# A change to a kernel

A Trainium2 kernel in Tile for eight cores. Each change is traced through the code before it is run; then its result is given, and at the end why.

## The inputs

From the reference program:

~~~python
D_MODEL = 1024
BATCH = 1
SEQ = 256
DEPTH = 2
HEAD_DIM = 64
ROPE_THETA = 10000.0
EPS = 1e-6
NEG = -1e30
TINY = 1e-30
FORCE_SCORE = 1e9
DIL_PAIRS = ((128, 1), (512, 4), (2048, 16))
N_DIL = 3
A_HEADS_PER_GROUP = 8
A_HEADS = N_DIL * A_HEADS_PER_GROUP
A_BLOCK = 128
A_OUT = A_HEADS_PER_GROUP * HEAD_DIM
B_Q_HEADS = 8
B_KV_HEADS = 2
B_GQA = B_Q_HEADS // B_KV_HEADS
CMP_LEN = 32
CMP_STRIDE = 16
CMP_HIDDEN = 256
SEL_LEN = 64
N_SELECT = 16
WIN = 512
B_BLOCK = 128
B_OUT = B_Q_HEADS * HEAD_DIM
D_FF = 2816
CONV_W = 3
A_QKV = 3 * A_HEADS * HEAD_DIM
B_QD = B_Q_HEADS * HEAD_DIM
B_KV = 3 * 2 * B_KV_HEADS * HEAD_DIM
B_GATE = 3 * B_Q_HEADS
MERGE = 2 * D_MODEL
N_IN = A_QKV + B_QD + B_KV + B_GATE + MERGE
IN_SPLITS = (A_QKV, A_QKV + B_QD, A_QKV + B_QD + B_KV, A_QKV + B_QD + B_KV + B_GATE)
kernel_name = 'hybrid_dilated_nsa_convffn'
_drawn_inputs = setup_float32
def setup_float32(seed: int = 0) -> dict:
    key = jax.random.key(0)
    ks = jax.random.split(key, 18)
    def nrm(k, shape, fan):
        return jax.random.normal(k, shape, jnp.float32) * fan ** -0.5
    def gain(k, shape):
        return 1.0 + 0.01 * jax.random.normal(k, shape, jnp.float32)
    return {
        'x': jax.random.normal(ks[0], (BATCH, SEQ, D_MODEL), jnp.float32),
        'norm_mix_g': gain(ks[1], (DEPTH, D_MODEL)),
        'w_in': nrm(ks[2], (DEPTH, D_MODEL, N_IN), D_MODEL),
        'a_q_g': gain(ks[3], (DEPTH, HEAD_DIM)),
        'a_k_g': gain(ks[4], (DEPTH, HEAD_DIM)),
        'b_q_g': gain(ks[5], (DEPTH, HEAD_DIM)),
        'b_k_g': gain(ks[6], (DEPTH, 3, HEAD_DIM)),
        'cmp_pos': 0.02 * jax.random.normal(ks[7], (DEPTH, 2, CMP_LEN, HEAD_DIM), jnp.float32),
        'cmp_w1': nrm(ks[8], (DEPTH, 2, CMP_LEN * HEAD_DIM, CMP_HIDDEN), CMP_LEN * HEAD_DIM),
        'cmp_w2': nrm(ks[9], (DEPTH, 2, CMP_HIDDEN, HEAD_DIM), CMP_HIDDEN),
        'w_proj_a': nrm(ks[10], (DEPTH, A_OUT, D_MODEL), A_OUT),
        'w_proj_b': nrm(ks[11], (DEPTH, B_OUT, D_MODEL), B_OUT),
        'w_out': nrm(ks[12], (DEPTH, D_MODEL, D_MODEL), D_MODEL),
        'norm_ffn_g': gain(ks[13], (DEPTH, D_MODEL)),
        'w_up': nrm(ks[14], (DEPTH, D_MODEL, 2 * D_FF), D_MODEL),
        'conv_w': nrm(ks[15], (DEPTH, CONV_W, D_FF), CONV_W),
        'conv_b': 0.01 * jax.random.normal(ks[16], (DEPTH, D_FF), jnp.float32),
        'w_down': nrm(ks[17], (DEPTH, D_FF, D_MODEL), D_FF),
    }
def setup_float32(seed=0):
    import zlib
    import numpy as np
    out = dict(_drawn_inputs(seed))
    spreads = {}
    factors = {'norm_mix_g': 8.0,
     'a_q_g': 8.0,
     'a_k_g': 8.0,
     'b_q_g': 8.0,
     'b_k_g': 8.0,
     'cmp_pos': 8.0,
     'norm_ffn_g': 5.255,
     'conv_b': 7.788}
    for name, (base, spread) in spreads.items():
        noise = np.random.default_rng([zlib.crc32(name.encode()), seed]).standard_normal(out[name].shape)
        drawn = base * np.exp(spread * noise) if base else spread * noise
        out[name] = __import__('jax').numpy.asarray(drawn.astype(out[name].dtype))
    for name, factor in factors.items():
        out[name] = (out[name] * factor).astype(out[name].dtype)
    return out
def setup_inputs():
    return {k: jnp.asarray(v).astype(jnp.bfloat16) for k, v in setup_float32(0).items()}
~~~

## The kernel

This version passes the check below. Parts that the changes do not touch are left out, as marked.

~~~python
import numpy as np
import concourse.bass as bass
from concourse import mybir
BF = mybir.dt.bfloat16
HF = mybir.dt.float16
F32 = mybir.dt.float32
I32 = mybir.dt.int32
ALU = mybir.AluOpType
ACTF = mybir.ActivationFunctionType
AX = mybir.AxisListType
ALL8 = ("core_a", "core_b", "hbm")
GROUPS = [list(range(8))]
NEG = -1e30
EPS = 1e-6
def input_shard_spec():
    return {
        "cmp_w1": (None, None, None, ALL8),
        "w_proj_a": (None, None, ALL8),
        "w_proj_b": (None, None, ALL8),
        "w_out": (None, None, ALL8),
        "conv_w": (None, None, ALL8),
        "conv_b": (None, ALL8),
        "w_down": (None, ALL8, None),
    }
def _host_tables():
    half = 32
    inv = (10000.0 ** (-np.arange(half, dtype=np.float32) / half)).astype(np.float32)
    def tabs(pos):
        ang = pos.astype(np.float32)[:, None] * inv[None, :]
        c, s = np.cos(ang), np.sin(ang)
        return np.concatenate([c, c], 1), np.concatenate([-s, s], 1)
    c, s = tabs(np.arange(256))
    rope = np.stack([c, s], 1).reshape(2, 128, 2, 64).transpose(1, 0, 2, 3)
    cc, sc = tabs(np.arange(15) * 16 + 31)
    ropec = np.stack([cc, sc], 1)
    q = np.arange(256)
    d = q[:, None] - q[None, :]
    causal = d >= 0
    ms = [causal & (d <= 128), causal & (d % 4 == 0), causal & (d % 16 == 0), causal]
    add = [np.where(m, 0.0, NEG).astype(np.float32) for m in ms]
    qm = np.zeros((128, 4, 384), np.float32)
    km = np.zeros((128, 4, 384), np.float32)
    for i, a in enumerate(add):
        qm[:, i, 0:128] = a[0:128, 0:128]
        qm[:, i, 128:384] = a[128:256, :]
        km[:, i, 0:256] = a[:, 0:128].T
        km[:, i, 256:384] = a[128:256, 128:256].T
    vc = (np.arange(15) * 16 + 31)[None, :] <= q[:, None]
    ac = np.where(vc, 0.0, NEG).astype(np.float32)
    cq = np.zeros((128, 2, 16), np.float32)
    cq[:, 0, :15] = ac[:128]
    cq[:, 1, :15] = ac[128:]
    ck = np.zeros((128, 256), np.float32)
    ck[:15] = ac.T
    valid = (q >= 31).astype(np.float32).reshape(2, 128).T
    return rope, ropec, qm, km, cq, ck, valid
def kernel(tc, ins, outs):
    import ml_dtypes
    nc = tc.nc
    pid = nc.partition_id()
    hv = pid // 4
    V, A, P, T, SP = nc.vector, nc.scalar, nc.gpsimd, nc.tensor, nc.sync
    rope_np, ropec_np, qm_np, km_np, cq_np, ck_np, valid_np = _host_tables()
    bfc = lambda a: np.ascontiguousarray(a.astype(ml_dtypes.bfloat16))
    f32c = lambda a: np.ascontiguousarray(a.astype(np.float32))
    d_rope = nc.inline_tensor(f32c(rope_np), name="c_rope")
    d_ropec = nc.inline_tensor(f32c(ropec_np), name="c_ropec")
    d_qm = nc.inline_tensor(bfc(qm_np), name="c_qm")
# ... lines 69 to 82 left out
    e2[4:, 1] = 1.0
    d_e2 = nc.inline_tensor(f32c(e2), name="c_e2")
    x_in, out = ins["x"], outs[0]
    w_in = ins["w_in"]
# ... lines 87 to 90 left out
    ):
        def ps(shape, dt=F32):
            return psp.tile(shape, dt, tag="ps", name="ps")
        def W(shape, dt, name, bufs=1):
            return wk.tile(shape, dt, tag=name, name=name, bufs=bufs)
        def C(shape, dt, name):
            return cst.tile(shape, dt, name=name)
        idb = C([128, 128], BF, "idb")
# ... lines 99 to 102 left out
        xnat = wk.tile([128, 2, 1024], BF, tag="cr", name="xnat")
# ... lines 104 to 113 left out
        V.memset(warm_src[:], 0.0)
        A.activation(dummy[:], dummy[:], ACTF.Exp)
        SP.dma_start(out=idb[:], in_=d_idb[:])
        SP.dma_start(out=R1[:16, :], in_=ins["norm_mix_g"][:, :].rearrange("l (k p) -> (l k) p", p=128))
        for b in range(2):
            SP.dma_start(out=xnat[:, b, :], in_=xsrc[:, b, :])
        Wqk = C([128, 8, 9, 64], BF, "Wqk")
        Wv = C([128, 8, 320], BF, "Wv")
        Wc = C([128, 8, 2, 2, 64], BF, "Wc")
        W1 = C([128, 32, 64], BF, "W1")
        Wm = [C([128, 8, 2, 128], BF, f"Wm{l}") for l in range(2)]
        Wg = [C([128, 8, 24], BF, f"Wg{l}") for l in range(2)]
        W2 = [C([64, 8, 192], BF, f"W2{l}") for l in range(2)]
        Wp = [C([128, 8, 128], BF, f"Wp{l}") for l in range(2)]
        Wo = [C([128, 8, 128], BF, f"Wo{l}") for l in range(2)]
        Wu = [C([128, 8, 2, 352], BF, f"Wu{l}") for l in range(2)]
        Wd = [C([128, 3, 1024], BF, f"Wd{l}") for l in range(2)]
        posn = [C([32, 2, 64], BF, f"posn{l}") for l in range(2)]
        def wrows(l, c0, c1):
            return w_in[l].rearrange("(k p) c -> p k c", p=128)[:, :, c0:c1]
        def pick(l, base, n, idx):
            return wrows(l, base, base + 64 * n).rearrange("p k (h d) -> p k h d", d=64)[:, :, bass.ds(idx, 1), :].rearrange("p k h d -> p k (h d)")
        def load_q(l):
            for h, base in enumerate((0, 512, 1024, 4608)):
                SP.dma_start(out=Wqk[:, :, h, :], in_=pick(l, base, 8, pid))
        def load_k(l):
            SP.dma_start(out=Wg[l][:], in_=wrows(l, 5888, 5912))
            if l == 0:
                SP.dma_start(out=e8[:], in_=d_e8[bass.ds(pid, 1), :].rearrange("a b -> (a b)").partition_broadcast(128))
            for i, base in enumerate((1536, 2048, 2560)):
                SP.dma_start(out=Wqk[:, :, 4 + i, :], in_=pick(l, base, 8, pid))
            for i, base in enumerate((5376, 5632)):
                SP.dma_start(out=Wqk[:, :, 7 + i, :], in_=pick(l, base, 2, hv))
        def load_c(l):
            for j in range(2):
                for h in range(2):
                    SP.dma_start(out=Wc[:, :, h, j, :], in_=wrows(l, 5120 + 128 * j + 64 * h, 5184 + 128 * j + 64 * h))
            SP.dma_start(out=posn[l][:], in_=ins["cmp_pos"][l].rearrange("j p d -> p j d"))
            for j in range(2):
                SP.dma_start(out=W1[64 * j:64 * j + 64, :, 32 * j:32 * j + 32], in_=ins["cmp_w1"][l, j].rearrange("(p d) h -> d p h", d=64))
            for j in range(2):
                SP.dma_start(out=W2[l][32 * j:32 * j + 32, :, 64 * j:64 * j + 64], in_=ins["cmp_w2"][l, j].rearrange("(r p) d -> p r d", p=32))
        def load_v(l):
            for g in range(3):
                SP.dma_start(out=Wv[:, :, 64 * g:64 * g + 64], in_=pick(l, 3072 + 512 * g, 8, pid))
            for i, base in enumerate((5504, 5760)):
                SP.dma_start(out=Wv[:, :, 192 + 64 * i:256 + 64 * i], in_=pick(l, base, 2, hv))
        def load_m(l):
            for j in range(2):
                SP.dma_start(out=Wm[l][:, :, j, :], in_=wrows(l, 5912 + 1024 * j, 6936 + 1024 * j).rearrange("p k (c f) -> p k c f", f=128)[:, :, bass.ds(pid, 1), :].rearrange("p k c f -> p k (c f)"))
        def load_post(l):
            SP.dma_start(out=Wp[l][0:64], in_=ins["w_proj_a"][l].rearrange("(r p) c -> p r c", p=64))
            SP.dma_start(out=Wp[l][64:128], in_=ins["w_proj_b"][l].rearrange("(r p) c -> p r c", p=64))
            SP.dma_start(out=Wo[l][:], in_=ins["w_out"][l].rearrange("(r p) c -> p r c", p=128))
        def load_ffn(l):
            for j in range(2):
                SP.dma_start(out=Wu[l][:, :, j, :], in_=ins["w_up"][l].rearrange("(k p) (j c f) -> p k j c f", p=128, j=2, f=352)[:, :, j, bass.ds(pid, 1), :].rearrange("p k c f -> p k (c f)"))
            SP.dma_start(out=Wd[l][:, 0:2, :], in_=ins["w_down"][l, 0:256, :].rearrange("(m p) d -> p m d", p=128))
            SP.dma_start(out=Wd[l][0:96, 2, :], in_=ins["w_down"][l, 256:352, :])
        V.memset(W1[:], 0.0)
        for l in range(2):
            V.memset(W2[l][:], 0.0)
        V.memset(R2[:], 0.0)
        nT = C([128, 768], BF, "nT")
        nTc = C([128, 256], BF, "nTc")
        V.memset(nT[:], 0.0)
        qZ = C([128, 4, 256], HF, "qZ")
        qZl = C([128, 4, 256], HF, "qZl")
# ... lines 182 to 184 left out
        V.memset(nTc[:], 0.0)
        vv = C([128, 2, 5, 65], HF, "vv")
        vcm = C([128, 65], HF, "vcm")
        PT = C([128, 5, 256], HF, "PT")
        PT1 = C([128, 5, 128], HF, "PT1")
        PTc = C([128, 256], HF, "PTc")
        hs = C([64, 32], HF, "hs")
        gss = [C([128, 258], HF, f"gs{m}") for m in range(3)]
        V.memset(vv[:, :, :, 64:65], 1.0)
        V.memset(vcm[:], 0.0)
        V.memset(vcm[0:15, 64:65], 1.0)
        V.memset(PTc[:], 0.0)
        V.memset(hs[:], 0.0)
        for m in range(3):
            V.memset(gss[m][:, 0:2], 0.0)
        rope = C([128, 2, 2, 64], F32, "rope")
        gains = C([128, 12, 64], BF, "gains")
        SP.dma_start(out=rope[:], in_=d_rope[:])
        for i, nm in enumerate(("a_q_g", "a_k_g", "b_q_g")):
            SP.dma_start(out=gains[:, 2 * i:2 * i + 2, :], in_=ins[nm][:, :].flatten().partition_broadcast(128).rearrange("p (l d) -> p l d", l=2))
        SP.dma_start(out=gains[:, 6:12, :], in_=ins["b_k_g"][:, :, :].flatten().partition_broadcast(128).rearrange("p (c d) -> p c d", d=64))
        e8 = C([128, 8], BF, "e8")
        e2t = C([64, 2], F32, "e2t")
        load_q(0)
        load_k(0)
        SP.dma_start(out=idh[:], in_=d_idh[:])
        load_c(0)
        ropec = C([15, 2, 64], F32, "ropec")
        SP.dma_start(out=ropec[:], in_=d_ropec[:])
        load_v(0)
        SP.dma_start(out=e2t[:], in_=d_e2[bass.ds(pid, 1), :].rearrange("a b -> (a b)").partition_broadcast(64))
        qm = C([128, 4, 384], BF, "qm")
        km = C([128, 4, 384], BF, "km")
        cq = C([128, 2, 16], BF, "cq")
        ck = C([128, 256], BF, "ck")
        valid = C([128, 2], F32, "valid")
        ohc = C([128, 128], BF, "ohc")
        SP.dma_start(out=valid[:], in_=d_valid[:])
        SP.dma_start(out=qm[:], in_=d_qm[:])
        SP.dma_start(out=km[:], in_=d_km[:])
        SP.dma_start(out=cq[:], in_=d_cq[:])
        SP.dma_start(out=ck[:], in_=d_ck[:])
        SP.dma_start(out=ohc[:], in_=d_oh[:, 0, :])
        SP.dma_start(out=R1[16:32, :], in_=ins["norm_ffn_g"][:, :].rearrange("l (k p) -> (l k) p", p=128))
        xown_n = C([128, 2, 128], BF, "xown_n")
        SP.dma_start(out=xown_n[:], in_=xsrc[:, :, bass.ds(pid * 128, 128)])
        gown_n = C([32, 128], BF, "gown_n")
        V.memset(gown_n[:], 0.0)
        load_m(0)
        SP.dma_start(out=idf[:], in_=d_idf[:])
# ... lines 235 to 241 left out
        evO = [[C([128, 8, 128], HF, f"evO{b}") for b in range(2)]] * 2
        evM = [[C([128, 8, 128], HF, f"evM{b}") for b in range(2)]] * 2
        evX = [[C([128, 8, 128], HF, f"evX{l}{b}") for b in range(2)] for l in range(2)]
        evD = [[C([128, 8, 128], HF, f"evD{b}") for b in range(2)]] * 2
        evY = [C([128, 8, 128], HF, f"evY{b}") for b in range(2)]
        evZ = [C([128, 8, 128], BF, f"evZ{b}") for b in range(2)]
        evC = [C([64, 8, 32], HF, f"evC{l}") for l in range(2)]
        evS = [C([128, 8, 2], F32, f"evS{l}") for l in range(3)]
        def warm(n):
            wp_ = ps([128, 256])
            for _ in range(n):
                T.matmul(wp_[:], lhsT=warm_src[:, 0:128], rhs=warm_src[:], start=True, stop=True)
        def newton(vin, shape, nm, dt=F32, o=None):
            y = W(shape, F32, nm + "_y")
            t = W(shape, F32, nm + "_t")
            o = W(shape, dt, nm + "_o") if o is None else o
            V.tensor_scalar(y[:].bitcast(I32), vin[:].bitcast(I32), -0.5, float(0x5F3759DF), ALU.mult, ALU.add)
            for i in range(2):
                V.tensor_tensor(t[:], y[:], y[:], ALU.mult)
                V.scalar_tensor_tensor(t[:], t[:], -0.5, vin[:], ALU.mult, ALU.mult)
                V.scalar_tensor_tensor(y[:] if i == 0 else o[:], t[:], 1.5, y[:], ALU.add, ALU.mult)
            return o
        def diag(rstd):
            dg = W([128, 2, 128], HF, "dg")
            for b in range(2):
                V.tensor_scalar(dg[:, b, :], idh[:], rstd[:, b:b + 1], None, ALU.mult)
            return dg
        def bcast_rows(rstd, dg=None):
            if dg is None:
                dg = diag(rstd)
            pb = ps([128, 256])
            T.matmul(pb[:], lhsT=ones_h[:], rhs=dg[:].rearrange("p b c -> p (b c)"), start=True, stop=True)
            rB = W([128, 256], F32, "rB")
            A.copy(rB[:], pb[:])
            return rB
        def rstd_of(ss):
            ms = W([128, 2], F32, "ms", 2)
            rstd = W([128, 2], F32, "rstd", 2)
            V.tensor_scalar(ms[:], ss, 1.0 / 1024, EPS, ALU.mult, ALU.add)
            P.tensor_tensor(rstd[:], ms[:], mhalf[:, 0:2], ALU.pow)
            return ms, rstd
        def build_tabs(l):
            tab = W([128, 2, 2, 9, 64], F32 if l == 0 else HF, f"tab{l}")
            for h0, nh, gi in ((0, 3, 0), (3, 1, 2), (4, 3, 1), (7, 1, 4), (8, 1, 5)):
                g = gains[:, gsel(gi, l), :].unsqueeze(1)
                for b in range(2):
                    P.tensor_tensor(tab[:, 0, b, h0:h0 + nh, :], rope[:, b, 0, :].unsqueeze(1).to_broadcast([128, nh, 64]), g.to_broadcast([128, nh, 64]), ALU.mult)
                    for s in range(2):
                        P.tensor_tensor(tab[:, 1, b, h0:h0 + nh, 32 * s:32 * s + 32], rope[:, b, 1, 32 * s:32 * s + 32].unsqueeze(1).to_broadcast([128, nh, 32]), g[:, :, 32 * (1 - s):32 * (1 - s) + 32].to_broadcast([128, nh, 32]), ALU.mult)
            return tab
        def build_tabc(l):
            tabc = W([15, 2, 64], F32, f"tabc{l}")
            P.tensor_tensor(tabc[:, 0, :], ropec[:, 0, :], gains[0:15, gsel(3, l), :], ALU.mult)
            for s in range(2):
                P.tensor_tensor(tabc[:, 1, 32 * s:32 * s + 32], ropec[:, 1, 32 * s:32 * s + 32], gains[0:15, gsel(3, l), 32 * (1 - s):32 * (1 - s) + 32], ALU.mult)
            for s in range(2):
                P.tensor_copy(W2[l][0:32, :, 128 + 32 * s:160 + 32 * s], W2[l][0:32, :, 32 * (1 - s):32 * (1 - s) + 32])
            return tabc
        def load_late0():
            load_post(0)
            for m in range(3):
                n = 128 if m < 2 else 96
                SP.dma_start(out=R2[m * 8:m * 8 + 6, 0:n], in_=ins["conv_w"][:, :, 128 * m:128 * m + n].rearrange("l i f -> (l i) f"))
                SP.dma_start(out=R2[m * 8 + 6:m * 8 + 8, 0:n], in_=ins["conv_b"][:, 128 * m:128 * m + n])
            SP.dma_start(out=gown_n[0:2, :], in_=ins["norm_mix_g"][:, bass.ds(pid * 128, 128)])
            SP.dma_start(out=gown_n[2:4, :], in_=ins["norm_ffn_g"][:, bass.ds(pid * 128, 128)])
        def gsel(gi, l):
            return gi * 2 + l if gi < 3 else 6 + 3 * l + gi - 3
        def fold_gates(l):
            V.tensor_tensor(Wg[l][:].rearrange("p k (j c) -> p (k j) c", c=8), Wg[l][:].rearrange("p k (j c) -> p (k j) c", c=8), e8[:].unsqueeze(1).to_broadcast([128, 24, 8]), ALU.mult)
            wgs = W([128, 24], F32, "wgs")
            V.reduce_sum(wgs[:], Wg[l][:].rearrange("p k (j c) -> p (k j) c", c=8), axis=AX.X)
            w3 = wgs[:].rearrange("p (k j) -> p k j", j=3)
            V.tensor_copy(Wgt[:, :, 0:2], w3[:, :, 1:3])
            V.tensor_copy(Wgt[:, :, 2:3], w3[:, :, 0:1])
        with tc.manual_schedule(), tc.collective(
            replica_groups=GROUPS,
            shared_outs=[t[:] for t in evO[0] + evM[0] + evX[0] + evX[1] + evD[0] + evY + evZ + evC + evS],
            sems=26,
        ) as cc:
            sems = list(cc.sems)
            def send(dst, src, **kw):
                sem = sems.pop(0)
                inc = cc.remote_dma_broadcast_einops(dst[:], src[:], remote_sem=sem, **kw)
                return lambda: cc.wait_inc(sem, inc, acquire=[dst[:]])
            def xchg(dst, src, **kw):
                send(dst, src, **kw)()
            def send_stats(x, ev):
                sqo = W([128, 256], BF, "sqo")
                A.activation(sqo[:], x, ACTF.Square)
                sp_ = ps([128, 2])
                for b in range(2):
                    T.matmul(sp_[:, b:b + 1], lhsT=sqo[:, b * 128:(b + 1) * 128], rhs=ones_b[:], start=True, stop=True)
                sv = W([128, 2], F32, "sv")
                A.copy(sv[:], sp_[:])
                return send(ev, sv, repeat="R p f -> S p R f")
            def recv_stats(ev):
                ss = W([128, 2], F32, "ss")
                V.reduce_sum(ss[:], ev[:].rearrange("p r f -> p f r"), axis=AX.X)
                return rstd_of(ss[:])
            def pos_bias(l):
                pp = ps([128, 32], BF)
                T.transpose(pp[:], posn[l][:].rearrange("p j d -> p (j d)"), idb[0:32, 0:32])
                pos = W([128, 32], BF, "pos")
                A.copy(pos[:], pp[:])
                pbi = ps([64, 1])
                for p_ in range(32):
                    T.matmul(pbi[:], lhsT=W1[:, p_, :], rhs=pos[:, p_:p_ + 1], start=(p_ == 0), stop=(p_ == 31))
                bi = W([64, 1], F32, "bi", 2)
                A.copy(bi[:], pbi[:])
                return bi
            COLS = (0, 4, 2, 6, 7)
            LOW = -3.0e38
            tab = build_tabs(0)
            tabc = None
            bi = None
            x1g = None
            for l in range(2):
                hp = l == 0
                if hp:
                    pt = ps([128, 16], BF)
                    T.transpose(pt[:], R1[0:16, :], idb[0:16, 0:16])
                    V.tensor_copy(gv[:], pt[:])
                    hT = W([128, 8, 256], HF, "hT")
# ... lines 366 to 394 left out
                def tok(src, k, b):
                    return src[:, k, b * 128:(b + 1) * 128] if hp else evY[b][:, k, :]
                def mm_all(o, lhsT, k, last):
                    if hp:
                        T.matmul(o, lhsT=lhsT, rhs=hT[:, k, :], start=(k == 0), stop=last)
                    else:
                        for b in range(2):
                            T.matmul(o[:, b * 128:(b + 1) * 128], lhsT=lhsT, rhs=evY[b][:, k, :], start=(k == 0 and b == 0), stop=(last and b == 1))
# ... lines 403 to 408 left out
                    ql = W([128, 2, 9, 64], HF, "ql")
                else:
                    cr = W([128, 2, 9, 64], HF, "cr")
                    qh = W([128, 2, 9, 64], HF, "qh")
                    r16 = W([128, 2, 9, 64], HF, "ql")
                kT = W([128, 3, 256], HF, "kT")
                tC = W([128, 2, 256], HF, "tC")
                st = {}
                def proj(b, w):
                    h0, nh = 4 * w, 4 + w
                    raw[b, w] = ps([128, 256 + 64 * w])
                    n_ = 0
                    for ip in range(npass):
                        src = hT if ip == 0 else hL
                        for k in range(8):
                            T.matmul(raw[b, w][:], lhsT=tok(src, k, b), rhs=Wqk[:, k, h0:h0 + nh, :].rearrange("p h d -> p (h d)"), start=(n_ == 0), stop=(n_ == 8 * npass - 1))
                            n_ += 1
                def post(b, w):
                    h0, nh = 4 * w, 4 + w
                    r = raw[b, w][:].rearrange("p (h d) -> p h d", d=64)
                    s2 = W([128, 5, 64], F32 if hp else BF, "s2", 2)
                    A.activation(s2[:, 0:nh, :], r, ACTF.Square)
                    if not hp:
                        A.copy(r16[:, b, h0:h0 + nh, :], r)
                        r = r16[:, b, h0:h0 + nh, :]
                    V.reduce_sum(ssq[:, b, h0:h0 + nh], s2[:, 0:nh, :], axis=AX.X)
                    ta = W([128, 5, 64], F32 if hp else HF, "ta", 2)
                    tb = W([128, 5, 64], F32 if hp else HF, "tb", 2)
                    V.tensor_tensor(ta[:, 0:nh, :], r, tab[:, 0, b, h0:h0 + nh, :], ALU.mult)
                    for s in range(2):
                        V.tensor_tensor(tb[:, 0:nh, 32 * s:32 * s + 32], r[:, :, 32 * (1 - s):32 * (1 - s) + 32], tab[:, 1, b, h0:h0 + nh, 32 * s:32 * s + 32], ALU.mult)
                    (P if hp or b == 0 else V).tensor_tensor(cr[:, b, h0:h0 + nh, :], ta[:, 0:nh, :], tb[:, 0:nh, :], ALU.add)
                def cproj():
                    pc = ps([128, 2, 256])
                    for h in range(2):
                        for k in range(8):
                            mm_all(pc[:, h, :], Wc[:, k, h].rearrange("p j d -> p (j d)"), k, k == 7)
                    return pc
                def scale_c():
                    V.tensor_tensor(tC[:], pc[:], rB[:].unsqueeze(1).to_broadcast([128, 2, 256]), ALU.mult)
                def hidden(ph):
                    tCv = tC[:].rearrange("p h (b s) -> p h b s", s=16)
                    for p_ in range(32):
                        T.matmul(ph[:], lhsT=W1[:, p_, :], rhs=tCv[:, :, p_ // 16:p_ // 16 + 15, p_ % 16], start=(p_ == 0), stop=(p_ == 31))
                    return ph
                gg = W([128, 2, 4], F32, "gg")
                g0 = W([64, 30], F32, "g0")
                g1 = W([64, 30], F32, "g1")
                def gelu_a():
                    A.activation(g0[:], ph[:], ACTF.Square, bias=bi[:])
                    V.tensor_scalar(g1[:], ph[:], bi[:], None, ALU.add)
                    V.tensor_scalar(g0[:], g0[:], 0.044715, 1.0, ALU.mult, ALU.add)
                    V.tensor_tensor(g0[:], g0[:], g1[:], ALU.mult)
                    A.activation(g0[:], g0[:], ACTF.Tanh, scale=0.7978845608028654)
                    V.tensor_scalar(g1[:], g1[:], 0.5, None, ALU.mult)
                def gelu_b():
                    V.scalar_tensor_tensor(hs[:, 0:30], g0[:], 1.0, g1[:], ALU.add, ALU.mult)
                    rx = send(evC[l], hs, repeat="R p f -> S p R f")
                    P.memset(Wp[0][:, 0, 0:1] if l == 0 else Wu[1][:, 0, 0, 0:1], 0.0)
                    if l == 0:
                        load_late0()
                        load_ffn(0)
                        load_q(1)
                    else:
                        load_ffn(1)
                    return rx
                pvs_ = {}
                def vproj_mm(b, k0, k1):
                    if b not in pvs_:
                        pvs_[b] = ps([128, 323])
                    t = pvs_[b]
                    for k in range(k0, k1):
                        T.matmul(t[:, 0:320], lhsT=tok(hT, k, b), rhs=Wv[:, k, :], start=(k == 0), stop=False)
                        T.matmul(t[:, 320:323], lhsT=tok(hT, k, b), rhs=Wgt[:, k, :], start=False, stop=(k == 7))
                def vproj_out(b):
                    t = pvs_[b]
                    A.activation(vv[:, b, :, 0:64], t[:, 0:320].rearrange("p (h d) -> p h d", d=64), ACTF.Copy, scale=rstd[:, b:b + 1])
                    A.activation(gg[:, b, 1:4], t[:, 320:323], ACTF.Tanh, scale=hr[:, b:b + 1])
                V.memset(gg[:, :, 0:1], 1.0)
                rq = W([128, 2, 9], F32 if hp else HF, "rq")
                def ssq_eps(b):
                    V.tensor_scalar(ssq[:, b, :], ssq[:, b, :], 1.0 / 64, epm[:, b:b + 1], ALU.mult, ALU.add)
                def pow_rq(b):
                    P.tensor_tensor(rq[:, b, :], ssq[:, b, :], mhalf[:, 0:9], ALU.pow)
                order = ((0, 0), (1, 0), (0, 1), (1, 1)) if hp else ((0, 0), (0, 1), (1, 0), (1, 1))
                for i_, (b, w) in enumerate(order):
# ... lines 495 to 504 left out
                    if (b, w) == (0, 1):
                        ssq_eps(0)
                        pow_rq(0)
                rB = bcast_rows(rstd, dg)
                pc = cproj()
                if hp:
                    bi = pos_bias(0)
                ssq_eps(1)
                if not hp:
                    pow_rq(1)
                scale_c()
                ph_ = ps([64, 30])
                pq, pk_, pl = ps([128, 2, 256], HF), ps([128, 2, 256], HF), ps([128, 256], HF)
                def masks():
                    X0 = ps([128, 3, 128])
                    X1 = ps([128, 2, 256])
                    X2 = ps([128, 2, 256])
                    T.matmul(X0[:], lhsT=idb[:], rhs=qm[:, 0:3, 0:128], start=True, stop=False)
                    T.matmul(X1[:], lhsT=idb[:], rhs=qm[:, 0:2, 128:384], start=True, stop=False)
                    T.matmul(X2[:], lhsT=idb[:], rhs=qm[:, 2:4, 128:384], start=True, stop=False)
                    return X0, X1, X2
                def mask3():
                    X3 = ps([128, 512])
                    T.matmul(X3[:, 0:384], lhsT=idb[:], rhs=qm[:, 3, :], start=True, stop=False)
                    T.matmul(X3[:, 384:512], lhsT=idb[:], rhs=qm[:, 3, 0:128], start=False, stop=False)
                    return X3
                if hp:
                    ph = hidden(ph_)
                    X0, X1, X2 = masks()
                else:
                    X0, X1, X2 = masks()
                    ph = hidden(ph_)
                rqb = lambda b: rq[:, b, :].unsqueeze(2).to_broadcast([128, 9, 64])
                qdst = cr if hp else qh
                V.tensor_tensor(qdst[:, 0], cr[:, 0], rqb(0), ALU.mult)
# ... lines 540 to 554 left out
                def tp(srcs, pq, pk_, pl):
                    for bb in range(2):
                        for j, c in ((0, 0), (1, 2)):
                            T.transpose(pq[:, j, bb * 128:(bb + 1) * 128], srcs[:, bb, c:c + 2, :].rearrange("p h d -> p (h d)"), idh[:])
                        for j, c in ((0, 4), (1, 6)):
                            T.transpose(pk_[:, j, bb * 128:(bb + 1) * 128], srcs[:, bb, c:c + 2, :].rearrange("p h d -> p (h d)"), idh[:])
                        T.transpose(pl[:, bb * 128:(bb + 1) * 128], srcs[:, bb, 7:9, :].rearrange("p h d -> p (h d)"), idh[:])
# ... lines 562 to 570 left out
                def smm(o, qi, j, qb, last):
                    T.matmul(o, lhsT=qZ[:, qi, qb * 128:qb * 128 + 128], rhs=kT[:, j, 0:128 * (qb + 1)], start=False, stop=last)
# ... lines 573 to 578 left out
                smm(X2[:, 1, :], 3, 1, 1, True)
                smm(X3[:, 0:128], 3, 1, 0, False)
                smm(X3[:, 128:384], 3, 2, 1, False)
                smm(X3[:, 384:512], 3, 2, 0, True)
                mx = W([128, 8], F32, "mx")
                nm = W([128, 6], BF, "nm")
                def mxr(c, n, src):
                    V.tensor_reduce(out=mx[:, c:c + n], in_=src, op=ALU.max, axis=AX.X)
                def gates(b):
                    V.tensor_scalar(gg[:, b, :], gg[:, b, :], 0.5, 0.5, ALU.mult, ALU.add)
                    V.tensor_tensor(gg[:, b, 3:4], gg[:, b, 3:4], valid[:, b:b + 1], ALU.mult)
                if hp:
                    mxr(0, 1, X0[:].rearrange("p a b -> p (a b)"))
                rx_c()
                rc = W([64, 8, 15], HF, "rc")
                rct = W([64, 8, 15], HF, "rct")
                if hp:
                    vproj_out(0)
                A.activation(rct[:], evC[l][:, :, 0:15], ACTF.Copy, scale=e2t[:, 0:1])
                if not hp:
                    vproj_out(0)
                V.scalar_tensor_tensor(rc[:], evC[l][:, :, 15:30], e2t[:, 1:2], rct[:], ALU.mult, ALU.add)
                if not hp:
                    mxr(0, 1, X0[:].rearrange("p a b -> p (a b)"))
                mxr(1, 1, X1[:].rearrange("p a b -> p (a b)"))
                mxr(2, 2, X2[:])
                V.tensor_scalar(nm[:, 0:1], mx[:, 0:1], -1.0, None, ALU.mult)
                V.tensor_scalar(nm[:, 1:2], mx[:, 1:2], mx[:, 2:3], -1.0, ALU.max, ALU.mult)
                if hp:
                    kTl = W([128, 3, 256], HF, "kTl")
                    pq2, pk2, pl2 = ps([128, 2, 256], HF), ps([128, 2, 256], HF), ps([128, 256], HF)
                    tp(ql, pq2, pk2, pl2)
                    A.copy(kTl[:, 0:2, :], pk2[:])
                    A.copy(kTl[:, 2, :], pl2[:])
                    V.tensor_copy(qZl[0:64, 0:4:2, :], pq2[0:64])
                    V.tensor_copy(qZl[64:128, 1:4:2, :], pq2[64:128])
                mxr(4, 1, X3[:, 0:128])
                mxr(5, 1, X3[:, 384:512])
                mxr(6, 1, X3[:, 128:384])
                V.tensor_scalar(nm[:, 2:6], mx[:, 3:7], -1.0, None, ALU.mult)
                pk = ps([15, 192])
                for r in range(8):
                    T.matmul(pk[:], lhsT=rc[:, r, :], rhs=W2[l][:, r, :], start=(r == 0), stop=(r == 7))
                kss = W([15, 1], F32, "kss")
                rk = W([15, 1], F32, "rk")
                kj = W([15, 64], F32, "kj")
                A.activation(kj[:], pk[:, 0:64], ACTF.Square, accum_out=kss[:])
                V.tensor_scalar(kss[:], kss[:], 1.0 / 64, EPS, ALU.mult, ALU.add)
                P.tensor_tensor(rk[:], kss[:], mhalf[0:15, 0:1], ALU.pow)
                if l == 0:
                    tab = build_tabs(1)
                HI = [(kT, qZ)]
                LO = [(kT, qZl), (kTl, qZ)] if hp else []
                def terms0(tl):
                    for a_, q_ in tl:
                        T.matmul(T0[:], lhsT=a_[:, 0, 0:128], rhs=q_[:, 0:2, :], start=False, stop=False)
                def terms1(tl):
                    for a_, q_ in tl:
                        T.matmul(T1[:], lhsT=a_[:, 1, 0:128], rhs=q_[:, 2:4, :], start=False, stop=False)
                def terms2(tl):
                    for a_, q_ in tl:
                        T.matmul(T2[:, 0:256], lhsT=a_[:, 2, 0:128], rhs=q_[:, 3, :], start=False, stop=False)
                        T.matmul(T2[:, 256:384], lhsT=a_[:, 2, 128:256], rhs=q_[:, 3, 128:256], start=False, stop=False)
                def terms3(tl):
                    for a_, q_ in tl:
                        T.matmul(T3[:, 0:2, :], lhsT=a_[:, 0, 128:256], rhs=q_[:, 0:2, 128:256], start=False, stop=False)
                        T.matmul(T3[:, 2:4, :], lhsT=a_[:, 1, 128:256], rhs=q_[:, 2:4, 128:256], start=False, stop=False)
                T0 = ps([128, 2, 256])
                T.matmul(T0[:], lhsT=idb[:], rhs=km[:, 0:2, 0:256], start=True, stop=False)
                terms0(HI)
                pn = ps([1, 256], BF)
                for b in range(2):
                    T.transpose(pn[:, b * 128:(b + 1) * 128], nm[:, b:b + 1], idb[:])
                A.copy(nT[0:1, 0:256], pn[:])
                T1 = ps([128, 2, 256])
                T.matmul(T1[:], lhsT=idb[:], rhs=km[:, 2:4, 0:256], start=True, stop=False)
                terms1(HI)
                terms0(LO)
                T.matmul(T0[:], lhsT=ohc[:], rhs=nT[:, 0:256].unsqueeze(1).to_broadcast([128, 2, 256]), start=False, stop=True)
                A.activation(PT[:, 0:2, :], T0[:], ACTF.Exp, scale=0.125)
                A.copy(vcm[0:15, 0:64], pk[:, 64:128])
                ka = W([15, 64], F32, "ka")
                kb = W([15, 64], F32, "kb")
                V.tensor_tensor(ka[:], pk[:, 0:64], tabc[:, 0, :], ALU.mult)
                V.tensor_tensor(kb[:], pk[:, 128:192], tabc[:, 1, :], ALU.mult)
                V.tensor_tensor(ka[:], ka[:], kb[:], ALU.add)
                T3 = ps([128, 4, 128])
                T.matmul(T3[:], lhsT=idb[:], rhs=km[:, :, 256:384], start=True, stop=False)
                terms3(HI)
                pnb = ps([1, 512], BF)
                for i, c in enumerate((3, 2, 4, 5)):
                    T.transpose(pnb[:, i * 128:(i + 1) * 128], nm[:, c:c + 1], idb[:])
                V.tensor_copy(nT[0:1, 256:768], pnb[:])
                kh = W([15, 2, 2, 64], HF, "kh")
                kab = ka[:].unsqueeze(1).to_broadcast([15, 2, 64])
                V.tensor_scalar(kh[:, 0], kab, rk[:], None, ALU.mult)
                nk = 1
# ... lines 676 to 722 left out
                def pvs(u, b, i, hs_):
                    items = []
                    for h in hs_:
                        items.append((PT[:, h, 128 * b:128 * b + 128], vv[:, 0, h, :]))
                        if b == 1:
                            items.append((PT1[:, h, :], vv[:, 1, h, :]))
                    for n, (lt, rt) in enumerate(items):
                        T.matmul(u[:, i, :], lhsT=lt, rhs=rt, start=(n == 0), stop=(n == len(items) - 1))
# ... lines 731 to 741 left out
                def f_max(b):
                    V.tensor_scalar(rs_[b][:], us_[b][:, :, 64], 1e-30, None, ALU.max)
                def f_rec(b):
                    V.reciprocal(rs_[b][:], rs_[b][:])
                def f_gw(b):
                    V.tensor_tensor(gw[b][:], rs_[b][:], gg[:, b, :], ALU.mult)
                    A.activation(osb[:, b, 0:64], us_[b][:, 0, 0:64], ACTF.Copy, scale=gw[b][:, 0:1])
                def f_t(b, i):
                    if i == 1:
                        V.tensor_scalar(t1[b][:], us_[b][:, 1, 0:64], gw[b][:, 1:2], None, ALU.mult)
                    else:
                        V.scalar_tensor_tensor(t1[b][:] if i == 2 else osb[:, b, 64:128], us_[b][:, i, 0:64], gw[b][:, i:i + 1], t1[b][:], ALU.mult, ALU.add)
# ... lines 754 to 841 left out
                NN = (128, 128, 96)
                def up(pp_, m, j, b):
                    n = NN[m]
                    for k in range(8):
                        T.matmul(pp_[0:n, hb(b)], lhsT=Wu[l][:, k, j, 128 * m:128 * m + n], rhs=h2[b][:, k, :], start=(k == 0), stop=(k == 7))
# ... lines 847 to 855 left out
                GR = ((0, 4), (4, 2), (6, 2))
                def down(b, q, m):
                    n = NN[m]
                    c0, w_ = GR[q]
                    if (b, q) not in pds:
                        pds[b, q] = ps([128, w_, 128])
                    for s_ in range(w_):
                        T.matmul(pds[b, q][:, s_, :], lhsT=Wd[l][0:n, m, 128 * (c0 + s_):128 * (c0 + s_) + 128], rhs=act[0:n, m, hb(b)], start=(m == 0 and s_ == 0), stop=(m == 2 and s_ == w_ - 1))
                pcs, pus = {}, {}
                def conv(m):
                    n = NN[m]
                    pcs[m] = ps([128, 256])
                    for i in range(3):
                        T.matmul(pcs[m][0:n, :], lhsT=dgw[0:n, l, m, i, 0:n], rhs=gss[m][0:n, i:i + 256], start=(i == 0), stop=(i == 2))
                def upu(m):
                    pus[m] = ps([128, 256])
                    up(pus[m], m, 1, 0)
                    up(pus[m], m, 1, 1)
# ... lines 874 to 956 left out
~~~

## The check

Each version is built for the chip and then run in the instruction-level simulator with its race detector on. The run must end, and the outputs must be finite and agree with the reference within bounds. A version can fail by a data race, a semaphore race, a deadlock, NaN or inf, wrong values, a read of memory that it has not written, or a refusal by the build. The simulator fills memory that was never written with NaN and refuses most reads of bytes that still belong to an earlier tile. Tile gives a tile its slot at its first write; tiles of one tag take their slots in the order in which the code first writes them, while other ready work may be reordered; a deadlock over slots is found when the kernel is built. The race detector takes semaphore waits and drains, with what follows from them, as order. Queue order serves between TensorE's matmuls and transposes, except in the row-tile case below; on another engine it does not order a compute instruction's write after an earlier compute instruction's read, whatever the distance. It also counts as data races, when nothing orders them, two engines on one PSUM bank and 32-partition quadrant, reads included; two matmuls from different row tiles of one tiling mode into one bank and quadrant; and two Pool instructions in which different Q7 cores both read or both write the same 16 partitions, the cores being counted from each operand's start partition. A wait on an engine's compute instruction covers its earlier compute instructions. Most reads of SBUF or PSUM bytes last written under another tensor's name are refused, padding included.

## Change 1, to the kernel above

~~~diff
--- before.py
+++ after.py
@@ -14,7 +14,8 @@
 EPS = 1e-6
 def input_shard_spec():
     return {
-        "cmp_w1": (None, None, None, ALL8),
+        "cmp_w1": (None, "core_a", None, "hbm"),
+        "cmp_pos": (None, "core_a", None, None),
         "w_proj_a": (None, None, ALL8),
         "w_proj_b": (None, None, ALL8),
         "w_out": (None, None, ALL8),
@@ -59,6 +60,7 @@
     nc = tc.nc
     pid = nc.partition_id()
     hv = pid // 4
+    cw = pid // 2
     V, A, P, T, SP = nc.vector, nc.scalar, nc.gpsimd, nc.tensor, nc.sync
     rope_np, ropec_np, qm_np, km_np, cq_np, ck_np, valid_np = _host_tables()
     bfc = lambda a: np.ascontiguousarray(a.astype(ml_dtypes.bfloat16))
@@ -119,16 +121,16 @@
             SP.dma_start(out=xnat[:, b, :], in_=xsrc[:, b, :])
         Wqk = C([128, 8, 9, 64], BF, "Wqk")
         Wv = C([128, 8, 320], BF, "Wv")
-        Wc = C([128, 8, 2, 2, 64], BF, "Wc")
-        W1 = C([128, 32, 64], BF, "W1")
+        Wc = C([128, 8, 2, 64], BF, "Wc")
+        W1 = C([128, 16, 128], BF, "W1")
         Wm = [C([128, 8, 2, 128], BF, f"Wm{l}") for l in range(2)]
         Wg = [C([128, 8, 24], BF, f"Wg{l}") for l in range(2)]
-        W2 = [C([64, 8, 192], BF, f"W2{l}") for l in range(2)]
+        W2 = [C([128, 2, 192], BF, f"W2{l}") for l in range(2)]
         Wp = [C([128, 8, 128], BF, f"Wp{l}") for l in range(2)]
         Wo = [C([128, 8, 128], BF, f"Wo{l}") for l in range(2)]
         Wu = [C([128, 8, 2, 352], BF, f"Wu{l}") for l in range(2)]
         Wd = [C([128, 3, 1024], BF, f"Wd{l}") for l in range(2)]
-        posn = [C([32, 2, 64], BF, f"posn{l}") for l in range(2)]
+        posn = [C([16, 128], BF, f"posn{l}") for l in range(2)]
         def wrows(l, c0, c1):
             return w_in[l].rearrange("(k p) c -> p k c", p=128)[:, :, c0:c1]
         def pick(l, base, n, idx):
@@ -146,13 +148,11 @@
                 SP.dma_start(out=Wqk[:, :, 7 + i, :], in_=pick(l, base, 2, hv))
         def load_c(l):
             for j in range(2):
-                for h in range(2):
-                    SP.dma_start(out=Wc[:, :, h, j, :], in_=wrows(l, 5120 + 128 * j + 64 * h, 5184 + 128 * j + 64 * h))
-            SP.dma_start(out=posn[l][:], in_=ins["cmp_pos"][l].rearrange("j p d -> p j d"))
+                SP.dma_start(out=Wc[:, :, j, :], in_=pick(l, 5120, 4, cw))
+            SP.dma_start(out=posn[l][:], in_=ins["cmp_pos"][l, 0].rearrange("(i q) d -> i (q d)", q=2))
+            SP.dma_start(out=W1[:], in_=ins["cmp_w1"][l, 0].rearrange("(i q) h -> q i h", q=128))
             for j in range(2):
-                SP.dma_start(out=W1[64 * j:64 * j + 64, :, 32 * j:32 * j + 32], in_=ins["cmp_w1"][l, j].rearrange("(p d) h -> d p h", d=64))
-            for j in range(2):
-                SP.dma_start(out=W2[l][32 * j:32 * j + 32, :, 64 * j:64 * j + 64], in_=ins["cmp_w2"][l, j].rearrange("(r p) d -> p r d", p=32))
+                SP.dma_start(out=W2[l][:, :, 128 * j:128 * j + 64], in_=ins["cmp_w2"][l, j].rearrange("(f p) d -> p f d", p=128))
         def load_v(l):
             for g in range(3):
                 SP.dma_start(out=Wv[:, :, 64 * g:64 * g + 64], in_=pick(l, 3072 + 512 * g, 8, pid))
@@ -170,9 +170,6 @@
                 SP.dma_start(out=Wu[l][:, :, j, :], in_=ins["w_up"][l].rearrange("(k p) (j c f) -> p k j c f", p=128, j=2, f=352)[:, :, j, bass.ds(pid, 1), :].rearrange("p k c f -> p k (c f)"))
             SP.dma_start(out=Wd[l][:, 0:2, :], in_=ins["w_down"][l, 0:256, :].rearrange("(m p) d -> p m d", p=128))
             SP.dma_start(out=Wd[l][0:96, 2, :], in_=ins["w_down"][l, 256:352, :])
-        V.memset(W1[:], 0.0)
-        for l in range(2):
-            V.memset(W2[l][:], 0.0)
         V.memset(R2[:], 0.0)
         nT = C([128, 768], BF, "nT")
         nTc = C([128, 256], BF, "nTc")
@@ -188,7 +185,7 @@
         PT = C([128, 5, 256], HF, "PT")
         PT1 = C([128, 5, 128], HF, "PT1")
         PTc = C([128, 256], HF, "PTc")
-        hs = C([64, 32], HF, "hs")
+        hs = C([128, 16], HF, "hs")
         gss = [C([128, 258], HF, f"gs{m}") for m in range(3)]
         V.memset(vv[:, :, :, 64:65], 1.0)
         V.memset(vcm[:], 0.0)
@@ -204,7 +201,7 @@
             SP.dma_start(out=gains[:, 2 * i:2 * i + 2, :], in_=ins[nm][:, :].flatten().partition_broadcast(128).rearrange("p (l d) -> p l d", l=2))
         SP.dma_start(out=gains[:, 6:12, :], in_=ins["b_k_g"][:, :, :].flatten().partition_broadcast(128).rearrange("p (c d) -> p c d", d=64))
         e8 = C([128, 8], BF, "e8")
-        e2t = C([64, 2], F32, "e2t")
+        e2t = C([128, 2], F32, "e2t")
         load_q(0)
         load_k(0)
         SP.dma_start(out=idh[:], in_=d_idh[:])
@@ -212,7 +209,7 @@
         ropec = C([15, 2, 64], F32, "ropec")
         SP.dma_start(out=ropec[:], in_=d_ropec[:])
         load_v(0)
-        SP.dma_start(out=e2t[:], in_=d_e2[bass.ds(pid, 1), :].rearrange("a b -> (a b)").partition_broadcast(64))
+        SP.dma_start(out=e2t[:], in_=d_e2[bass.ds(pid, 1), :].rearrange("a b -> (a b)").partition_broadcast(128))
         qm = C([128, 4, 384], BF, "qm")
         km = C([128, 4, 384], BF, "km")
         cq = C([128, 2, 16], BF, "cq")
@@ -245,7 +242,7 @@
         evD = [[C([128, 8, 128], HF, f"evD{b}") for b in range(2)]] * 2
         evY = [C([128, 8, 128], HF, f"evY{b}") for b in range(2)]
         evZ = [C([128, 8, 128], BF, f"evZ{b}") for b in range(2)]
-        evC = [C([64, 8, 32], HF, f"evC{l}") for l in range(2)]
+        evC = [C([128, 8, 16], HF, f"evC{l}") for l in range(2)]
         evS = [C([128, 8, 2], F32, f"evS{l}") for l in range(3)]
         def warm(n):
             wp_ = ps([128, 256])
@@ -295,7 +292,7 @@
             for s in range(2):
                 P.tensor_tensor(tabc[:, 1, 32 * s:32 * s + 32], ropec[:, 1, 32 * s:32 * s + 32], gains[0:15, gsel(3, l), 32 * (1 - s):32 * (1 - s) + 32], ALU.mult)
             for s in range(2):
-                P.tensor_copy(W2[l][0:32, :, 128 + 32 * s:160 + 32 * s], W2[l][0:32, :, 32 * (1 - s):32 * (1 - s) + 32])
+                P.tensor_copy(W2[l][:, :, 64 + 32 * s:96 + 32 * s], W2[l][:, :, 32 * (1 - s):32 * (1 - s) + 32])
             return tabc
         def load_late0():
             load_post(0)
@@ -340,14 +337,14 @@
                 V.reduce_sum(ss[:], ev[:].rearrange("p r f -> p f r"), axis=AX.X)
                 return rstd_of(ss[:])
             def pos_bias(l):
-                pp = ps([128, 32], BF)
-                T.transpose(pp[:], posn[l][:].rearrange("p j d -> p (j d)"), idb[0:32, 0:32])
-                pos = W([128, 32], BF, "pos")
+                pp = ps([128, 16], BF)
+                T.transpose(pp[:], posn[l][:], idb[0:16, 0:16])
+                pos = W([128, 16], BF, "pos")
                 A.copy(pos[:], pp[:])
-                pbi = ps([64, 1])
-                for p_ in range(32):
-                    T.matmul(pbi[:], lhsT=W1[:, p_, :], rhs=pos[:, p_:p_ + 1], start=(p_ == 0), stop=(p_ == 31))
-                bi = W([64, 1], F32, "bi", 2)
+                pbi = ps([128, 1])
+                for p_ in range(16):
+                    T.matmul(pbi[:], lhsT=W1[:, p_, :], rhs=pos[:, p_:p_ + 1], start=(p_ == 0), stop=(p_ == 15))
+                bi = W([128, 1], F32, "bi", 2)
                 A.copy(bi[:], pbi[:])
                 return bi
             COLS = (0, 4, 2, 6, 7)
@@ -412,7 +409,7 @@
                     qh = W([128, 2, 9, 64], HF, "qh")
                     r16 = W([128, 2, 9, 64], HF, "ql")
                 kT = W([128, 3, 256], HF, "kT")
-                tC = W([128, 2, 256], HF, "tC")
+                tC = W([128, 256], HF, "tC")
                 st = {}
                 def proj(b, w):
                     h0, nh = 4 * w, 4 + w
@@ -439,21 +436,21 @@
                         V.tensor_tensor(tb[:, 0:nh, 32 * s:32 * s + 32], r[:, :, 32 * (1 - s):32 * (1 - s) + 32], tab[:, 1, b, h0:h0 + nh, 32 * s:32 * s + 32], ALU.mult)
                     (P if hp or b == 0 else V).tensor_tensor(cr[:, b, h0:h0 + nh, :], ta[:, 0:nh, :], tb[:, 0:nh, :], ALU.add)
                 def cproj():
-                    pc = ps([128, 2, 256])
-                    for h in range(2):
-                        for k in range(8):
-                            mm_all(pc[:, h, :], Wc[:, k, h].rearrange("p j d -> p (j d)"), k, k == 7)
+                    pc = ps([128, 256])
+                    for k in range(8):
+                        mm_all(pc[:], Wc[:, k].rearrange("p j d -> p (j d)"), k, k == 7)
                     return pc
                 def scale_c():
-                    V.tensor_tensor(tC[:], pc[:], rB[:].unsqueeze(1).to_broadcast([128, 2, 256]), ALU.mult)
+                    V.tensor_tensor(tC[0:64, :], pc[0:64, :], rB[0:64, :], ALU.mult)
+                    V.tensor_tensor(tC[64:128, 0:255], pc[64:128, 1:256], rB[64:128, 1:256], ALU.mult)
                 def hidden(ph):
-                    tCv = tC[:].rearrange("p h (b s) -> p h b s", s=16)
-                    for p_ in range(32):
-                        T.matmul(ph[:], lhsT=W1[:, p_, :], rhs=tCv[:, :, p_ // 16:p_ // 16 + 15, p_ % 16], start=(p_ == 0), stop=(p_ == 31))
+                    tCv = tC[:].rearrange("p (b s) -> p b s", s=16)
+                    for p_ in range(16):
+                        T.matmul(ph[:], lhsT=W1[:, p_, :], rhs=tCv[:, p_ // 8:p_ // 8 + 15, 2 * p_ % 16], start=(p_ == 0), stop=(p_ == 15))
                     return ph
                 gg = W([128, 2, 4], F32, "gg")
-                g0 = W([64, 30], F32, "g0")
-                g1 = W([64, 30], F32, "g1")
+                g0 = W([128, 15], F32, "g0")
+                g1 = W([128, 15], F32, "g1")
                 def gelu_a():
                     A.activation(g0[:], ph[:], ACTF.Square, bias=bi[:])
                     V.tensor_scalar(g1[:], ph[:], bi[:], None, ALU.add)
@@ -462,7 +459,7 @@
                     A.activation(g0[:], g0[:], ACTF.Tanh, scale=0.7978845608028654)
                     V.tensor_scalar(g1[:], g1[:], 0.5, None, ALU.mult)
                 def gelu_b():
-                    V.scalar_tensor_tensor(hs[:, 0:30], g0[:], 1.0, g1[:], ALU.add, ALU.mult)
+                    V.scalar_tensor_tensor(hs[:, 0:15], g0[:], 1.0, g1[:], ALU.add, ALU.mult)
                     rx = send(evC[l], hs, repeat="R p f -> S p R f")
                     P.memset(Wp[0][:, 0, 0:1] if l == 0 else Wu[1][:, 0, 0, 0:1], 0.0)
                     if l == 0:
@@ -513,7 +510,7 @@
                 if not hp:
                     pow_rq(1)
                 scale_c()
-                ph_ = ps([64, 30])
+                ph_ = ps([128, 15])
                 pq, pk_, pl = ps([128, 2, 256], HF), ps([128, 2, 256], HF), ps([128, 256], HF)
                 def masks():
                     X0 = ps([128, 3, 128])
@@ -590,14 +587,15 @@
                 if hp:
                     mxr(0, 1, X0[:].rearrange("p a b -> p (a b)"))
                 rx_c()
-                rc = W([64, 8, 15], HF, "rc")
-                rct = W([64, 8, 15], HF, "rct")
+                rc = W([128, 2, 2, 15], HF, "rc")
+                rct = W([128, 2, 2, 15], HF, "rct")
+                ev4 = evC[l][:].rearrange("p (j h f) c -> p j h f c", j=2, h=2)
                 if hp:
                     vproj_out(0)
-                A.activation(rct[:], evC[l][:, :, 0:15], ACTF.Copy, scale=e2t[:, 0:1])
+                A.activation(rct[:], ev4[:, :, 0, :, 0:15], ACTF.Copy, scale=e2t[:, 0:1])
                 if not hp:
                     vproj_out(0)
-                V.scalar_tensor_tensor(rc[:], evC[l][:, :, 15:30], e2t[:, 1:2], rct[:], ALU.mult, ALU.add)
+                V.scalar_tensor_tensor(rc[:], ev4[:, :, 1, :, 0:15], e2t[:, 1:2], rct[:], ALU.mult, ALU.add)
                 if not hp:
                     mxr(0, 1, X0[:].rearrange("p a b -> p (a b)"))
                 mxr(1, 1, X1[:].rearrange("p a b -> p (a b)"))
@@ -612,18 +610,19 @@
                     A.copy(kTl[:, 2, :], pl2[:])
                     V.tensor_copy(qZl[0:64, 0:4:2, :], pq2[0:64])
                     V.tensor_copy(qZl[64:128, 1:4:2, :], pq2[64:128])
-                mxr(4, 1, X3[:, 0:128])
-                mxr(5, 1, X3[:, 384:512])
-                mxr(6, 1, X3[:, 128:384])
-                V.tensor_scalar(nm[:, 2:6], mx[:, 3:7], -1.0, None, ALU.mult)
                 pk = ps([15, 192])
-                for r in range(8):
-                    T.matmul(pk[:], lhsT=rc[:, r, :], rhs=W2[l][:, r, :], start=(r == 0), stop=(r == 7))
+                for f in range(2):
+                    T.matmul(pk[:, 0:128], lhsT=rc[:, 0, f, :], rhs=W2[l][:, f, 0:128], start=(f == 0), stop=False)
+                    T.matmul(pk[:, 128:192], lhsT=rc[:, 1, f, :], rhs=W2[l][:, f, 128:192], start=False, stop=(f == 1))
                 kss = W([15, 1], F32, "kss")
                 rk = W([15, 1], F32, "rk")
                 kj = W([15, 64], F32, "kj")
                 A.activation(kj[:], pk[:, 0:64], ACTF.Square, accum_out=kss[:])
                 V.tensor_scalar(kss[:], kss[:], 1.0 / 64, EPS, ALU.mult, ALU.add)
+                mxr(4, 1, X3[:, 0:128])
+                mxr(5, 1, X3[:, 384:512])
+                mxr(6, 1, X3[:, 128:384])
+                V.tensor_scalar(nm[:, 2:6], mx[:, 3:7], -1.0, None, ALU.mult)
                 P.tensor_tensor(rk[:], kss[:], mhalf[0:15, 0:1], ALU.pow)
                 if l == 0:
                     tab = build_tabs(1)
@@ -656,11 +655,11 @@
                 terms0(LO)
                 T.matmul(T0[:], lhsT=ohc[:], rhs=nT[:, 0:256].unsqueeze(1).to_broadcast([128, 2, 256]), start=False, stop=True)
                 A.activation(PT[:, 0:2, :], T0[:], ACTF.Exp, scale=0.125)
-                A.copy(vcm[0:15, 0:64], pk[:, 64:128])
                 ka = W([15, 64], F32, "ka")
                 kb = W([15, 64], F32, "kb")
                 V.tensor_tensor(ka[:], pk[:, 0:64], tabc[:, 0, :], ALU.mult)
-                V.tensor_tensor(kb[:], pk[:, 128:192], tabc[:, 1, :], ALU.mult)
+                V.tensor_tensor(kb[:], pk[:, 64:128], tabc[:, 1, :], ALU.mult)
+                A.copy(vcm[0:15, 0:64], pk[:, 128:192])
                 V.tensor_tensor(ka[:], ka[:], kb[:], ALU.add)
                 T3 = ps([128, 4, 128])
                 T.matmul(T3[:], lhsT=idb[:], rhs=km[:, :, 256:384], start=True, stop=False)
~~~

### Trace

1. Hunks in order.
 - Shard spec: `cmp_w1` splits dim 1 over core_a and dim 3 over hbm; `cmp_pos` splits dim 1 over core_a.
 - `cw = pid // 2`.
 - Shapes: Wc [128,8,2,64], W1 [128,16,128], W2 [128,2,192], posn [16,128].
 - `load_c` is rewritten; the memsets of W1 and W2 go.
 - hs [128,16], e2t [128,2] (broadcast to 128), evC [128,8,16].
 - `build_tabc` copies W2 columns 0:64 rotated into 64:128, on all partitions.
 - `pos_bias`: 16 matmuls, bi [128,1].
 - tC [128,256]; `cproj`, `scale_c` and `hidden` are rewritten; g0 and g1 [128,15]; ph_ [128,15].
 - rc and rct [128,2,2,15] through the view `ev4`.
 - pk: two column groups; the `mxr` calls on X3 move behind the kss step.
 - The key rotation and value columns of pk change places; the vcm copy moves after kb.

2. Does each core load matching pieces? The tuple ALL8 names core_a first, and `w_down` sharded by ALL8 pairs with `w_up` picked by pid, so pid = 4·core_a + 2·core_b + hbm. Then cw = 2·core_a + core_b. `pick(l, 5120, 4, cw)` takes columns 5120 + 64·cw, which in the old layout `5120 + 128 * j + 64 * h` is j = core_a, h = core_b. For pid 0, 3, 7, cw is 0, 1, 3, within the four heads. The local `cmp_w1[l, 0]` is that j, and its 128 hidden columns are half hbm. Local index 0 on a dimension of size one is in bounds. Consistent.

3. W1 and posn without memset. `"(i q) h -> q i h", q=128` on 2048 rows gives i = 16, filling all of [128,16,128]. Row 64·p + d lands at i = p//2, q = 64·(p%2) + d. posn row i holds positions 2i and 2i+1, so its transpose puts the same q on partitions. In `pos_bias`, trips 0, 8 and 15 multiply W1[:, i] with pos[:, i]: start at 0, stop at 15. The transpose input is [16,128], identity [16,16], output [128,16] bf16. All bytes that are read come from a DMA or the copy.

4. Is the shifted half of tC right, and is anything unwritten read? Both j copies of Wc are equal, so partitions 0:64 and 64:128 of pc hold the same projection. `tC[64:128, 0:255]` takes pc columns 1:256, so the upper half holds token t+1. Column 255 of the upper half is never written. `2 * p_ % 16` is (2p)%16. Trip 0 reads tokens 0, 16, …, 224; trip 7 reads 14, …, 238; trip 8 reads 16, …, 240; trip 15 reads 30, …, 254. The largest is 254, so column 255 stays unread. Each trip contracts positions 2p and 2p+1 against W1[:, p]. The old form used 16·(p//16 + block) + p%16 with p up to 31: the same tokens.

5. Operands of `scale_c`: one PSUM input and one SBUF input, both from partition 64 in the second instruction; the offset of one fp32 element is element aligned. The Trainium skill's page on PSUM allows VectorE one PSUM tensor input and reads at element alignment. `cproj` in layer 1 starts only at k=0, b=0; the b=1 half then finds clear bits and overwrites. That is one of the two idioms on that page.

6. Hidden exchange. The hidden output is 15 columns on 128 partitions; hs columns 0:15 are written, and column 15 is zero from `V.memset(hs[:], 0.0)`. `send(evC[l], hs, repeat="R p f -> S p R f")` needs f = 16, p = 128, R = 8: evC fits. The increment returned by the call is what the closure waits for, and evC is still per layer. Its wait is `rx_c()`, ahead of both reads.

7. Gather. `"p (j h f) c -> p j h f c"` with j=2, h=2 gives f=2, equal to the pid order. e2t selects h: `e2[4:, 1] = 1.0` sets the second weight for pid ≥ 4, matching hv = pid // 4. The selected slice for h=0 is slots 0, 1, 4, 5; for h=1 it is 2, 3, 6, 7. rct and rc are contiguous. Scale and scalar are [128,1] on 128 partitions.

8. Does the three-free-dimension input suit `scalar_tensor_tensor`? `ev4[:, :, 1, :, 0:15]` steps 64, 16, 1 with counts 2, 2, 15; these do not merge. The Trainium skill's page on scalar operands gives the tensor-tensor layout three 3-D patterns and no immediate; it does not say how many dimensions the scalar-tensor-tensor layout has. This stays open as a possible build refusal. The activation beside it has only one tensor input.

9. W2. `"(f p) d -> p f d", p=128` on 256 rows gives f=2; j=0 fills columns 0:64, j=1 fills 128:192. `build_tabc` fills 64:96 from 32:64 and 96:128 from 0:32, so all 192 columns are written. The Pool copy reads and writes partitions from 0 in both operands, so each core stays on its own partitions. The call for each layer is in left-out lines, as is the reload of W1 for layer 1.

10. pk group. f=0: columns 0:128 with start=True clear the bank's bits on the quadrant; columns 128:192 with start=False then overwrite. f=1 adds to both. Contraction is 128 rows, so there are no differing row tiles. The hidden halves f=0 and f=1 match the W2 row halves. Readers: keys 0:64, rotation 64:128 to kb, values 128:192 to vcm. The last two moved consistently. The vcm copy on ScalarE and kb on VectorE touch one bank; the tracker orders different engines on it.

11. Does moving the `mxr` calls on X3 create a slot cycle? The kss step on VectorE now waits for pk and stands before X3's last reads. A cycle needs pk, or a tile TensorE must write before it, to wait for X3's slot. In layer 0 the printed new tiles after the X3 scores are pq2, pk2, pl2 and pk, with up to two of pvs_. Counted from X3 as 0 in that order, pk is at most 6. With eight slots it reuses a tile from before X3. T0 is at most 7 and pn at most 8; pn's write follows the maxima in code. Layer 1 lacks the three transposes, so pk comes sooner. The pool's size and the place of `mask3()` are left out; nothing printed makes pk need X3's slot.

12. Moved waits: nm columns 2:6 are still written before the `pnb` transposes. rk on Pool follows the kss write by a tile dependency. The removed memsets carried no reader of their own, since no unwritten part of W1 or W2 is read. SBUF use shrinks.

13. Weighing: values, shapes and writers agree from load to PV. The riskiest new access is the shifted tC half, closed by the largest token 254. The 3-D operand in step 8 and the X3 slot order in step 11 are possible but not shown. The expected result is a run that agrees with the reference, with a build refusal the likeliest alternative.

Verdict before the run: it passes the check (chance of passing: 74 in 100).

### Result

The version was refused by the build.

~~~text
AssertionError: scalar_tensor_tensor: in0 lowers to [[128, 128], [64, 2], [16, 2], [1, 15]], which has 3 free dimensions of more than one element; the compiler back end takes at most two besides the partition dimension (contiguous dimensions merge: slice or rearrange the operand so that they do, or issue one scalar_tensor_tensor per outer index) (the compiler back end: "ScalarTensorTensor instruction requires 2D or 3D inputs")
~~~

## Trying a fix

Step 8 found this fault. The message's steps 64, 16, 1 with counts 2, 2, 15 are `ev4[:, :, 1, :, 0:15]`; [128, 128] is the partition dimension. A repair must leave two free dimensions, so one instruction per j drops [64, 2].

~~~diff
--- before.py
+++ after.py
@@ -596,5 +596,6 @@
                 if not hp:
                     vproj_out(0)
-                V.scalar_tensor_tensor(rc[:], ev4[:, :, 1, :, 0:15], e2t[:, 1:2], rct[:], ALU.mult, ALU.add)
+                for j in range(2):
+                    V.scalar_tensor_tensor(rc[:, j], ev4[:, j, 1, :, 0:15], e2t[:, 1:2], rct[:, j], ALU.mult, ALU.add)
                 if not hp:
                     mxr(0, 1, X0[:].rearrange("p a b -> p (a b)"))
~~~

Each input becomes two slots by 15 columns, with free steps 16 and 1, within the limit of two. The two trips write both halves of `rc` from the same slots as before, and no tile is added. The remaining risks are faults that the refusal hid: the activation's three free dimensions on the same view, the X3 slot order, and the left-out layer 1 reloads. A pass is more likely than not. Chance of passing: 77 in 100.

The patched version passed the check.

The run confirms that this instruction builds with two free dimensions in `ev4[:, j, 1, :, 0:15]` and that the change then agrees with the reference. The sentence before the run that gives each input the free steps 16 and 1 holds for that operand only: `rct[:, j]` has steps 15 and 1, which merge into one run of 30. The outcome on a chip is not shown: the patched version was not run on a chip. The patch cures the fault. It keeps the whole change and gives up only the single instruction. The `ACTF.Copy` activation passed with its three free dimensions unchanged. Another place to mend, not tried here, is the width of the slice: with all 16 columns of a slot taken, the two slots of one j would merge into one run of 32.

## Why change 1 failed

The rule that decides comes from the build's message: a `scalar_tensor_tensor` operand may keep at most two free dimensions of more than one element after contiguous ones merge. Before the change the operand was `evC[l][:, :, 15:30]`, with the eight slots and a run of 15 columns. There h was a column range in each slot, not one index out of a split slot dimension, so no third dimension arose.

On a chip. The build refuses this version, so no program exists and nothing reaches a chip.

The trace in hindsight. Step 8 reached the place and its arithmetic was right, but it left the operand limit open, and step 13 treated it as "possible but not shown" and forecast a pass. The count of free dimensions was complete in the printed code; what was missing was the instruction's limit. A hint lay in the code: the printed `scalar_tensor_tensor` operands of the version before the change, such as `evC[l][:, :, 15:30]` and `us_[b][:, i, 0:64]`, need at most two free dimensions, while the new one needs three.

The slot question in step 11 is not a fault: the patched version keeps the same order of pk and the X3 maxima and passed. The token counts in step 4 and the slot indices in step 7 hold on recount.

To carry over. When a change slices a regrouped tile for `scalar_tensor_tensor`, write each operand's steps and counts, merge what is contiguous, and check that at most two free dimensions of more than one element remain. A partial innermost slice such as 15 of 16 stops the merge.
